# A change to a kernel

A Trainium2 kernel in Tile for eight cores. Each change is traced through the code before it is run; then its result is given, and at the end why.

## The inputs

From the reference program:

~~~python
D_MODEL = 1024
BATCH = 1
SEQ = 1024
DEPTH = 1
PLE_DIM = 256
HG_WIDTH = D_MODEL // 2
HG_KDIM = 128
HG_HEADS = HG_WIDTH // HG_KDIM
HG_VDIM = HG_WIDTH // HG_HEADS
HG_CHUNK = 64
FOX_WIDTH = D_MODEL // 2
FOX_HDIM = 64
FOX_HEADS = FOX_WIDTH // FOX_HDIM
FOX_BLOCK = 128
D_FF = 4 * D_MODEL
N_IN = 4 * HG_WIDTH + 3 * FOX_WIDTH + FOX_HEADS + 2 * D_MODEL
LN_EPS = 1e-5
RMS_EPS = 1e-6
DEEPNORM_ALPHA = (2.0 * DEPTH) ** 0.25
DEEPNORM_BETA = (8.0 * DEPTH) ** -0.25
kernel_name = "hybrid_hgrn2_fox_deepnorm_block"
_drawn_inputs = setup_float32
def setup_float32(seed: int = 0) -> dict:
    key = jax.random.key(0)
    ks = jax.random.split(key, 20)
    f32 = jnp.float32
    nrm = lambda k, shape, s: jax.random.normal(k, shape, f32) * s
    beta = DEEPNORM_BETA
    return {
        "x": nrm(ks[0], (BATCH, SEQ, D_MODEL), 1.0),
        "p": nrm(ks[1], (DEPTH, BATCH, SEQ, PLE_DIM), 1.0),
        "ln0_g": 1.0 + nrm(ks[2], (D_MODEL,), 0.02),
        "ln0_b": nrm(ks[3], (D_MODEL,), 0.02),
        "w_in": nrm(ks[4], (DEPTH, D_MODEL, N_IN), D_MODEL ** -0.5),
        "hg_lb": nrm(ks[5], (DEPTH + 1, HG_WIDTH), 1.0),
        "hg_norm_g": 1.0 + nrm(ks[6], (DEPTH, HG_WIDTH), 0.02),
        "fox_fb": jnp.linspace(1.0, 4.0, FOX_HEADS, dtype=f32)[None, :] + nrm(ks[7], (DEPTH, FOX_HEADS), 0.1),
        "w_a": nrm(ks[8], (DEPTH, HG_WIDTH, D_MODEL), beta * HG_WIDTH ** -0.5),
        "w_b": nrm(ks[9], (DEPTH, FOX_WIDTH, D_MODEL), beta * FOX_WIDTH ** -0.5),
        "w_o": nrm(ks[10], (DEPTH, D_MODEL, D_MODEL), beta * D_MODEL ** -0.5),
        "ln1_g": 1.0 + nrm(ks[11], (DEPTH, D_MODEL), 0.02),
        "ln1_b": nrm(ks[12], (DEPTH, D_MODEL), 0.02),
        "w_ff1": nrm(ks[13], (DEPTH, D_MODEL, D_FF), beta * D_MODEL ** -0.5),
        "w_ff2": nrm(ks[14], (DEPTH, D_FF, D_MODEL), beta * D_FF ** -0.5),
        "w_pg": nrm(ks[15], (DEPTH, D_MODEL, D_MODEL), D_MODEL ** -0.5),
        "w_p": nrm(ks[16], (DEPTH, PLE_DIM, D_MODEL), beta * PLE_DIM ** -0.5),
        "ln2_g": 1.0 + nrm(ks[17], (DEPTH, D_MODEL), 0.02),
        "ln2_b": nrm(ks[18], (DEPTH, D_MODEL), 0.02),
    }
def setup_float32(seed=0):
    import zlib
    import numpy as np
    out = dict(_drawn_inputs(seed))
    spreads = {}
    factors = {'ln0_g': 2.819,
     'ln0_b': 2.917,
     'hg_lb': 6.58,
     'hg_norm_g': 30.343,
     'ln1_g': 7.846,
     'ln1_b': 8.111,
     'ln2_g': 23.703,
     'ln2_b': 23.957,
     'fox_fb': 2.685,
     'w_pg': 3.901}
    for name, (base, spread) in spreads.items():
        noise = np.random.default_rng([zlib.crc32(name.encode()), seed]).standard_normal(out[name].shape)
        drawn = base * np.exp(spread * noise) if base else spread * noise
        out[name] = __import__('jax').numpy.asarray(drawn.astype(out[name].dtype))
    for name, factor in factors.items():
        out[name] = (out[name] * factor).astype(out[name].dtype)
    return out
def setup_inputs():
    return {k: jnp.asarray(v).astype(jnp.bfloat16) for k, v in setup_float32(0).items()}
~~~

## The kernel

This version passes the check below. Parts that the changes do not touch are left out, as marked.

~~~python
import contextlib
import numpy as np
import ml_dtypes
import concourse.bass as bass
import concourse.tile as tile
from concourse import mybir
F32 = mybir.dt.float32
BF = mybir.dt.bfloat16
U8 = mybir.dt.uint8
ALU = mybir.AluOpType
AF = mybir.ActivationFunctionType
X = mybir.AxisListType.X
ALPHA = 2.0 ** 0.25
GROUPS = [list(range(8))]
CHIP = ("core_a", "core_b", "hbm")
def input_shard_spec():
    return {
        "x": (None, CHIP, None),
        "p": (None, None, CHIP, None),
        "fox_fb": (None, CHIP),
        "hg_lb": (None, ("core_b", "hbm")),
        "hg_norm_g": (None, ("core_b", "hbm")),
    }
# ... lines 24 to 37 left out
    mats.append(np.eye(128, dtype=bool))
    cb = np.stack(mats, 1).astype(np.float32)
# ... lines 40 to 44 left out
    cb = np.concatenate([cb, extra], 1).astype(ml_dtypes.bfloat16)
# ... lines 46 to 57 left out
def kernel(tc, ins, outs):
    nc = tc.nc
    pid = nc.partition_id()
    E = mybir.EngineType
    with tc.manual_schedule(engines={E.PE, E.Activation, E.DVE, E.SP}):
        _kernel(tc, ins, outs, pid)
def _kernel(tc, ins, outs, pid):
# ... lines 65 to 76 left out
    def after(a, b, how=None):
        tc.add_manual_dep(a.ins, b.ins.name, how or Sync, reason="order")
    with contextlib.ExitStack() as st:
        P1 = st.enter_context(tc.sbuf_pool(name="p1", bufs=1))
        WB = st.enter_context(tc.sbuf_pool(name="wb", bufs=12))
        PS = st.enter_context(tc.psum_pool(name="ps", bufs=1))
        sa = contextlib.ExitStack()
        PA = sa.enter_context(tc.sbuf_pool(name="pa", bufs=1))
        BUFS = {"d": 2, "s": 1, "f": 2, "acc": 2, "g": 1}
        def psum(tag, dtype=F32):
            return PS.tile([128, 512 if dtype == F32 else 1024], dtype, name=tag, tag=tag, bufs=BUFS[tag])
        def wtile(n):
            t = WB.tile([128, 4096], BF, name="w8k", tag="w8k")
            return t[:].rearrange("p (k c) -> p k c", k=n)
        queued = []
        def fetch(dst, src, depth=2):
            d = nc.sync.dma_start(out=dst, in_=src)
            if len(queued) >= depth:
                after(d, queued[-depth])
            queued.append(d)
        def load(ap, n, t=None, depth=2):
            v = wtile(n) if t is None else t[:].rearrange("p (k c) -> p k c", k=n)
            r = ap.rearrange("(k p) c -> p k c", p=128)
            for a in range(2):
                ks = slice(a * n // 2, (a + 1) * n // 2)
                fetch(v[:, ks, :], r[:, ks, :], depth)
            return v
        def exchange(o, i, stream, **kw):
            with tc.collective(replica_groups=GROUPS, shared_outs=[o], sems=1, stream=stream) as cc:
                (recv,) = cc.sems
                inc = cc.remote_dma_broadcast_einops(o, i, remote_sem=recv, **kw)
                trig = cc.last_trigger
                cc.wait_inc(recv, inc, acquire=[o])
            return trig
        ngate = [0]
        def pool_marker(trig):
            t = P1.tile([1, 1], F32, name="mark%d" % ngate[0])
            ngate[0] += 1
            m = nc.gpsimd.memset(t[:], 0.0)
            after(m, trig, NoSync)
            return m
        xt = P1.tile([128, 1024], BF, name="xt", tag="xt")
        nc.sync.dma_start(out=xt[:], in_=ins["x"][0])
        idt = P1.tile([128, 128], BF, name="idt")
        nc.sync.dma_start(out=idt[:], in_=id_d[:, :])
        ident = idt[:]
        vrow = P1.tile([35, 128], BF, name="vrow")
# ... lines 124 to 127 left out
        fb = PA.tile([128, 1], BF, name="fb")
        nc.sync.dma_start(out=fb[:], in_=ins["fox_fb"][0:1, 0:1].to_broadcast([128, 1]))
        lbrow = PA.tile([128, 2, 128], BF, name="lbrow")
        nc.sync.dma_start(out=lbrow[:], in_=ins["hg_lb"][:, :].unsqueeze(0).to_broadcast([128, 2, 128]))
        wfx = PA.tile([128, 8, 193], BF, name="wfx")
# ... lines 133 to 142 left out
        def load_hg(j):
            return nc.sync.dma_start(
                out=whg[:, :, j, :],
                in_=w_in[0, :, bass.ds(head * 128 + j * 512, 128)].rearrange("(k p) c -> p k c", p=128),
            )
        eps6 = P1.tile([128, 1], F32, name="eps6")
        nc.vector.memset(eps6[:], 1e-6)
        mhalf = P1.tile([128, 1], F32, name="mhalf")
        nc.vector.memset(mhalf[:], -0.5)
        warm = P1.tile([128, 1], F32, name="warm")
        nc.scalar.activation(warm[:], eps6[:], AF.Sigmoid)
        def ln_stats(srcs, tag):
            stt = P1.tile([128, len(srcs), 6], F32, name="lnst" + tag)
            for i, s in enumerate(srcs):
                nc.vector.bn_stats(stt[:, i, :], s)
            mv = P1.tile([128, 2], F32, name="lnmv" + tag)
            nc.vector.bn_aggr(mv[:], stt[:])
            r = P1.tile([128, 3], F32, name="lnr" + tag)
            nc.vector.tensor_scalar(r[:, 0:1], mv[:, 1:2], 1e-5, None, ALU.add)
            nc.gpsimd.tensor_tensor(r[:, 1:2], r[:, 0:1], mhalf[:], ALU.pow)
            nc.vector.scalar_tensor_tensor(r[:, 2:3], mv[:, 0:1], -1.0, r[:, 1:2], ALU.mult, ALU.mult)
            return r[:, 1:2], r[:, 2:3]
        vcol = P1.tile([128, 35], F32, name="vcol")
        def transpose_affine(src, g, b, dst):
            pst = [psum("f", BF), psum("f", BF)]
            for k in range(8):
                kk = k % 4
                nc.tensor.transpose(pst[k // 4][:, kk * 128 : (kk + 1) * 128], src[:, k * 128 : (k + 1) * 128], ident)
            for k in range(4):
                sl = slice(k * 128, (k + 1) * 128)
                nc.scalar.activation(dst[:, k, :], pst[0][:, sl], AF.Identity, scale=vcol[:, g + k : g + k + 1], bias=vcol[:, b + k : b + k + 1])
                nc.vector.tensor_scalar(dst[:, 4 + k, :], pst[1][:, sl], vcol[:, g + 4 + k : g + 5 + k], vcol[:, b + 4 + k : b + 5 + k], ALU.mult, ALU.add)
        psv0 = psum("d", BF)
        nc.tensor.transpose(psv0[:, 0:35], vrow[:], ident[0:35, 0:35])
        rstd, nmr = ln_stats([xt[:, 0:512], xt[:, 512:1024]], "0")
        xn = P1.tile([128, 1024], BF, name="xn", tag="xn")
        nc.vector.tensor_scalar(xn[:, 512:1024], xt[:, 512:1024], rstd, nmr, ALU.mult, ALU.add)
        nc.scalar.activation(xn[:, 0:512], xt[:, 0:512], AF.Identity, scale=rstd, bias=nmr)
        nc.vector.tensor_copy(vcol[:], psv0[:, 0:35])
        hown = P1.tile([128, 8, 128], BF, name="hown")
        transpose_affine(xn, 0, 8, hown)
        hall = P1.tile([128, 8, 8, 128], BF, name="hall", tag="hall")
# ... lines 185 to 191 left out
        after(load_hg(1), mk)
        load_hg(0)
        load_hg(3)
        cf = PA.tile([128, 2, 128], F32, name="cf")
        nc.sync.dma_start(out=cf[:], in_=cf_d[:, :].rearrange("p (m c) -> p m c", m=2))
        cb = P1.tile([128, 15, 128], BF, name="cb")
# ... lines 198 to 200 left out
        mu8 = PA.tile([128, 6, 128], U8, name="mu8")
        nc.sync.dma_start(out=mu8[:], in_=mu_d[:, :].rearrange("p (m c) -> p m c", m=6))
        gww = WB.tile([128, 4096], BF, name="w8k", tag="w8k")
        gw = gww[:, 0:2048].rearrange("p (k c) -> p k c", k=8)
        wp = gww[:, 2048:4096].rearrange("p (k c) -> p k c", k=2)
        nc.sync.dma_start(out=gw, in_=w_in[0, :, bass.ds(pid * 256 + 3592, 256)].rearrange("(k p) c -> p k c", p=128))
        pt = PA.tile([128, 256], BF, name="pt")
        nc.sync.dma_start(out=pt[:], in_=ins["p"][0, 0])
        nc.sync.dma_start(out=wp, in_=ins["w_p"][0].rearrange("(k p) c -> p k c", p=128))
        hhalf = wtile(4).rearrange("p r (k t) -> p r k t", k=8)
        wa = load(ins["w_a"][0], 4)
        wb64 = P1.tile([64, 8, 1024], BF, name="wb64")
        for a in range(2):
            fetch(wb64[:, 4 * a : 4 * a + 4, :], ins["w_b"][0].rearrange("(k p) c -> p k c", p=64)[:, 4 * a : 4 * a + 4, :])
        wo = [load(ins["w_o"][0, :, c * 512 : (c + 1) * 512], 8) for c in range(2)]
        wf1 = [load(ins["w_ff1"][0, :, c * 512 : (c + 1) * 512], 8) for c in range(6)]
        lbd = PA.tile([128, 2, 128], F32, name="lbd")
        nc.vector.tensor_tensor(lbd[:, 0, :], lbrow[:, 0, :], lbrow[:, 1, :], ALU.subtract)
        lbc = PA.tile([128, 3], F32, name="lbc")
# ... lines 220 to 226 left out
        fbf = PA.tile([128, 1], F32, name="fbf")
        nc.vector.tensor_copy(fbf[:], fb[:])
        qa = PA.tile([128, 1024], BF, name="qa")
        ka = PA.tile([128, 1024], BF, name="ka")
        nc.gpsimd.memset(qa[64:96, :], 0.0)
        nc.gpsimd.memset(ka[64:96, :], 0.0)
        nc.gpsimd.memset(qa[64:67, :], 1.0)
        nc.gpsimd.memset(qa[96:128, :], 0.0)
        nc.gpsimd.memset(ka[96:128, :], 0.0)
        nc.gpsimd.memset(ka[96:99, :], 1.0)
        va = PA.tile([128, 8, 128], BF, name="va")
        nc.gpsimd.memset(va[:], 1.0)
        fxl = PA.tile([128, 8], F32, name="fxl")
        stall = PA.tile([128, 9, 128], BF, name="stall")
        nc.gpsimd.memset(stall[:, 0, :], 0.0)
# ... lines 242 to 245 left out
        for g in range(2):
            ps = psum("f")
            for r in range(4):
                for k in range(8):
                    nc.tensor.matmul(ps[:, r * 65 : r * 65 + 65], hall[:, g * 4 + r, k, :], wfx[:, k, 128:193], start=(k == 0), stop=(k == 7))
            psv = ps[:, 0:260].rearrange("p (r c) -> p r c", r=4)
            nc.vector.tensor_copy(fxl[:, g * 4 : g * 4 + 4], psv[:, :, 64])
            nc.scalar.copy(va[:, g * 4 : g * 4 + 4, 0:64], psv[:, :, 0:64])
        ps = psum("d")
# ... lines 255 to 257 left out
        lf = PA.tile([128, 4, 128], F32, name="lf")
        lff = lf[:].rearrange("p c k -> p (c k)")
# ... lines 260 to 265 left out
        sgf = PA.tile([128, 512], F32, name="sgf", tag="sg32", bufs=2)
        nc.scalar.activation(sgf[:], psf[:], AF.Sigmoid)
        kT = PA.tile([128, 512], BF, name="kT")
# ... lines 269 to 272 left out
        sgq = PA.tile([128, 512], F32, name="sgq", tag="sg32", bufs=2)
        nc.scalar.activation(sgq[:], psq[:], AF.Sigmoid)
        qT = PA.tile([128, 512], BF, name="qT")
# ... lines 276 to 279 left out
        sgg = PA.tile([128, 512], F32, name="sgg", tag="sg32", bufs=2)
        nc.scalar.activation(sgg[:], psg[:], AF.Sigmoid)
        og = PA.tile([128, 512], F32, name="og")
        nc.vector.scalar_tensor_tensor(og[:], psg[:], hngf, sgg[:], ALU.mult, ALU.mult)
        lh = PA.tile([128, 4, 128], BF, name="lh")
        ll = PA.tile([128, 4, 128], BF, name="ll")
        fsm = PA.tile([128, 6, 8], F32, name="fsm")
        nc.vector.tensor_scalar(fsm[:, 0, :], fxl[:], fbf[:], None, ALU.add)
        nc.vector.scalar_tensor_tensor(fsm[:, 1, :], fsm[:, 0, :], -1.0, fsm[:, 0, :], ALU.mult, ALU.max)
        nc.vector.tensor_scalar(fsm[:, 0, :], fsm[:, 0, :], 0.0, None, ALU.min)
        nc.vector.memset(fsm[:, 3, 0:1], 0.0)
        nc.vector.memset(fsm[:, 4, :], 1.0)
        nc.scalar.preload_act_table_set("natural_log_exp_and_others")
        nc.scalar.activation(lff, lff, AF.Ln)
        nc.scalar.copy(lh[:].rearrange("p c k -> p (c k)"), lff)
        nc.vector.tensor_tensor(ll[:], lf[:], lh[:], ALU.subtract)
        nc.scalar.activation(fsm[:, 1, :], fsm[:, 1, :], AF.Exp, scale=-1.0)
        nc.scalar.activation(fsm[:, 1, :], fsm[:, 1, :], AF.Ln, bias=1.0)
        nc.vector.tensor_tensor(fsm[:, 2, :], fsm[:, 1, :], fsm[:, 0, :], ALU.subtract)
        nc.vector.tensor_tensor_scan(fsm[:, 3, 1:8], fsm[:, 4, 0:7], fsm[:, 2, 0:7], 0.0, ALU.mult, ALU.add)
        for c in range(2):
            ps = psum("f")
            for k in range(8):
                nc.tensor.matmul(ps[:], wfx[:, k, 0:128], hall[:, c * 4 : c * 4 + 4, k, :], start=(k == 0), stop=(k == 7))
            nc.vector.tensor_copy(ka[0:64, c * 512 : (c + 1) * 512], ps[64:128, :])
            nc.scalar.activation(qa[0:64, c * 512 : (c + 1) * 512], ps[0:64, :], AF.Copy, scale=0.125)
        c3 = PA.tile([128, 8, 3], BF, name="c3")
        cr = PA.tile([128, 8], F32, name="cr")
        def fox_c():
            psc = psum("g")
            nc.tensor.matmul(psc[:, 0:8], cf[:, 0, :], fsm[:, 2, :], start=True, stop=False)
            nc.tensor.matmul(psc[:, 0:8], cf[:, 1, :], fsm[:, 3, :], start=False, stop=True)
            nc.vector.tensor_copy(c3[:, :, 0], psc[:, 0:8])
            nc.vector.tensor_tensor(cr[:], psc[:, 0:8], c3[:, :, 0], ALU.subtract)
            nc.vector.tensor_copy(c3[:, :, 1], cr[:])
            nc.vector.tensor_tensor(c3[:, :, 2], cr[:], c3[:, :, 1], ALU.subtract)
        def fox_crow(c):
            ps = psum("f")
            for b in range(4):
                nc.tensor.matmul(ps[0:3, b * 128 : (b + 1) * 128], c3[:, c * 4 + b, :], ident, start=True, stop=True)
            nc.scalar.copy(ka[64:67, c * 512 : (c + 1) * 512], ps[0:3, :])
        def halves(t, h):
            return t[:].rearrange("p (b two h) -> p b two h", two=2, h=h)
        etile = {}
        def D(name, terms):
            ps = psum("d")
            for c in range(4):
                mm = [(m, s, src) for (m, s) in terms[c] for src in (lh, ll)]
                for n, (m, s, src) in enumerate(mm):
                    nc.tensor.matmul(ps[:, c * 128 : (c + 1) * 128], src[:, s, :], cb[:, m, :], start=(n == 0), stop=(n == len(mm) - 1))
            e = PA.tile([128, 512], BF, name="E", tag="E", bufs=3)
            nc.scalar.activation(e[:], ps[:], AF.Exp)
            etile[name] = e
        TERMS = {lev: [[(lev, c)] for c in range(4)] for lev in range(7)}
# ... lines 334 to 337 left out
        SEQ = ["suf"] + list(range(7)) + ["l128", "l256", "pre"]
        ks = PA.tile([128, 512], BF, name="ks")
        kst = PA.tile([128, 4, 128], BF, name="kst")
        stt = PA.tile([128, 128], BF, name="stt")
        sT = PA.tile([128, 4, 128], BF, name="sT")
        s128 = PA.tile([128, 2, 128], BF, name="s128")
        s256 = PA.tile([128, 2, 256], BF, name="s256")
        qp = PA.tile([128, 512], BF, name="qp")
        hsel = PA.tile([128, 128], BF, name="hsel")
        vv = PA.tile([128, 4, 128], BF, name="vv")
        wt = {}
        def proj_v():
            psv = psum("g")
            for c in range(4):
                for k in range(8):
                    nc.tensor.matmul(psv[:, c * 128 : (c + 1) * 128], hhalf[:, c, k, :], whg[:, k, 2, :], start=(k == 0), stop=(k == 7))
            nc.scalar.copy(vv[:].rearrange("p c k -> p (c k)"), psv[:])
        def state():
            pst = psum("s", BF)
            for c in range(4):
                nc.tensor.transpose(pst[:, c * 128 : (c + 1) * 128], ks[:, c * 128 : (c + 1) * 128], ident)
            nc.vector.tensor_copy(kst[:].rearrange("p c k -> p (c k)"), pst[:, 0:512])
        def state2():
            pss = psum("s")
            for c in range(4):
                nc.tensor.matmul(pss[:, 0:128], kst[:, c, :], vv[:, c, :], start=(c == 0), stop=(c == 3))
            nc.vector.tensor_copy(stt[:], pss[:, 0:128])
            exchange(stall[:, 1:9, :], stt[:], "st", repeat="R p f -> S p R f")
        def diag():
            ps = psum("s")
            for c in range(4):
                sl = slice(c * 128, (c + 1) * 128)
                nc.tensor.matmul(ps[:, sl], kT[:, sl], qT[:, sl], start=True, stop=True)
            nc.vector.tensor_tensor(sT[:], ps[:].rearrange("p (c t) -> p c t", c=4), idt[:].unsqueeze(1).to_broadcast([128, 4, 128]), ALU.mult)
        def W(name):
            e = etile[name]
            if name == "suf":
                nc.vector.tensor_tensor(ks[:], e[:], kT[:], ALU.mult)
                return
            if name == "pre":
                nc.vector.tensor_tensor(qp[:], e[:], qT[:], ALU.mult)
                return
            h = {"l128": 128, "l256": 256}.get(name) or 1 << name
            w = PA.tile([128, 512], BF, name="W", tag="W", bufs=3)
            ev, wv, qv, kv = halves(e, h), halves(w, h), halves(qT, h), halves(kT, h)
            nc.gpsimd.tensor_tensor(wv[:, :, 0, :], ev[:, :, 0, :], kv[:, :, 0, :], ALU.mult)
            nc.vector.tensor_tensor(wv[:, :, 1, :], ev[:, :, 1, :], qv[:, :, 1, :], ALU.mult)
            wt[name] = w
        def S(name):
            if name == "suf":
                state()
                return
            if name == "pre":
                return
            w = wt[name]
            ps = psum("s")
            pv = ps[:].rearrange("p (c t) -> p c t", c=4)
            if name == "l128":
                for c in range(2):
                    nc.tensor.matmul(ps[:, c * 128 : (c + 1) * 128], w[:, c * 256 : c * 256 + 128], w[:, c * 256 + 128 : c * 256 + 256], start=True, stop=True)
                nc.vector.tensor_copy(s128[:].rearrange("p c t -> p (c t)"), ps[:, 0:256])
                return
            if name == "l256":
                for c in range(2):
                    nc.tensor.matmul(ps[:, c * 256 : (c + 1) * 256], w[:, c * 128 : (c + 1) * 128], w[:, 256:512], start=True, stop=True)
                nc.vector.tensor_copy(s256[:].rearrange("p c t -> p (c t)"), ps[:])
                return
            for c in range(4):
                sl = slice(c * 128, (c + 1) * 128)
                nc.tensor.matmul(ps[:, sl], w[:, sl], w[:, sl], start=True, stop=True)
            if name < 5:
                nc.vector.copy_predicated(sT[:], mu8[:, name : name + 1, :].to_broadcast([128, 4, 128]), pv)
            elif name == 5:
                for o in (0, 64):
                    nc.vector.tensor_copy(sT[o : o + 32, :, o + 32 : o + 64], pv[o : o + 32, :, o + 32 : o + 64])
            else:
                nc.vector.tensor_copy(sT[0:64, :, 64:128], pv[0:64, :, 64:128])
        mx = PA.tile([128, 8], F32, name="mx")
        m2 = PA.tile([128, 8, 2], BF, name="m2")
        mr = PA.tile([128, 8], F32, name="mr")
        ob = PA.tile([64, 8, 128], BF, name="ob")
        def FM(i):
            mm = PA.tile([128, 2], F32, name="mm", tag="mm", bufs=3)
# ... lines 421 to 430 left out
            if nch == 2:
                nc.vector.tensor_tensor(mx[:, i : i + 1], mm[:, 0:1], mm[:, 1:2], ALU.max)
        def FR(c):
            s4 = slice(4 * c, 4 * c + 4)
            nc.vector.tensor_scalar(m2[:, s4, 0], mx[:, s4], -1.0, None, ALU.mult)
            nc.vector.scalar_tensor_tensor(mr[:, s4], mx[:, s4], -1.0, m2[:, s4, 0], ALU.mult, ALU.subtract)
            nc.vector.tensor_copy(m2[:, s4, 1], mr[:, s4])
            ps = psum("f")
            for b in range(4):
                nc.tensor.matmul(ps[0:2, b * 128 : (b + 1) * 128], m2[:, 4 * c + b, :], ident, start=True, stop=True)
            nc.vector.tensor_copy(qa[96:98, c * 512 : (c + 1) * 512], ps[0:2, :])
        pts = {}
        po = {}
        def FE(c, j):
            if j == 0:
                po[c] = psum("acc")
            t0 = max(j * 128, c * 512)
            n = (c + 1) * 512 - t0
            ps = psum("f")
            dg = j >= 4 * c
            nc.tensor.matmul(ps[:, 0:n], ka[:, j * 128 : (j + 1) * 128], qa[:, t0 : t0 + n], start=True, stop=not dg)
            if dg:
                nc.tensor.matmul(ps[:, 0:128], ident, cb[:, 12, :], start=False, stop=True)
            p = PA.tile([128, 512], BF, name="PT", tag="PT", bufs=3)
            nc.scalar.activation(p[:, 0:n], ps[:, 0:n], AF.Exp)
            pts[c, j] = p, t0, n
            if j > 0:
                FA(c, j - 1)
        def FA(c, j):
            p, t0, n = pts[c, j]
            nc.tensor.matmul(po[c][:, t0 - c * 512 : 512], va[:, j, :], p[:, 0:n], start=(j == 0), stop=(j == 4 * c + 3))
        def FEND(c):
            FA(c, 4 * c + 3)
            rc = PA.tile([64, 512], F32, name="rc", tag="rc", bufs=2)
            nc.scalar.activation(rc[:], po[c][64:128, :], AF.Ln)
            nc.scalar.activation(rc[:], rc[:], AF.Exp, scale=-1.0)
            nc.vector.tensor_tensor(ob[:, 4 * c : 4 * c + 4, :].rearrange("p r t -> p (r t)"), po[c][0:64, :], rc[:], ALU.mult)
        gs = PA.tile([128, 8, 2, 128], BF, name="gs")
        gT = P1.tile([128, 16, 128], BF, name="gT")
        def G(n):
            i, c = n // 2, n % 2
            ps = psum("g")
            for k in range(8):
                nc.tensor.matmul(ps[:], gw[:, k, i * 128 : (i + 1) * 128], hall[:, c * 4 : c * 4 + 4, k, :], start=(k == 0), stop=(k == 7))
            nc.scalar.copy(gs[:, 4 * c : 4 * c + 4, i, :], ps[:].rearrange("p (r t) -> p r t", r=4))
            if n == 3:
                exchange(
                    gT[:].rearrange("p (r i) t -> p r (i t)", r=8),
                    gs[:].rearrange("p r i t -> p r (i t)"),
                    "ga",
                    rearrange="R P S F -> S P R F",
                )
        pp = P1.tile([128, 1024], BF, name="pp", tag="xn")
        ptT = PA.tile([128, 2, 128], BF, name="ptT")
        def PP(n):
            if n == 0:
                ps = psum("g", BF)
                for k in range(2):
                    nc.tensor.transpose(ps[:, k * 128 : (k + 1) * 128], pt[:, k * 128 : (k + 1) * 128], ident)
                nc.scalar.copy(ptT[:].rearrange("p k t -> p (k t)"), ps[:, 0:256])
                return
            c = n - 1
            ps = psum("g")
            for k in range(2):
                nc.tensor.matmul(ps[:], ptT[:, k, :], wp[:, k, c * 512 : (c + 1) * 512], start=(k == 0), stop=(k == 1))
            nc.scalar.copy(pp[:, c * 512 : (c + 1) * 512], ps[:])
# ... lines 497 to 503 left out
        fill = {
            0: [(FM, 0), (FM, 1)],
            1: [(state2,), (FM, 2), (FM, 3), (FR, 0)],
            2: [(G, 0), (FE, 0, 0), (FM, 4)],
            3: [(G, 1), (FE, 0, 1), (FM, 5)],
            4: [(G, 2), (FE, 0, 2), (FM, 6)],
            5: [(G, 3), (FE, 0, 3), (FM, 7), (FR, 1)],
            6: [(FEND, 0), (PP, 0), (FE, 1, 0), (FE, 1, 1)],
            7: [(FE, 1, 2), (PP, 1), (FE, 1, 3)],
            8: [(FE, 1, 4), (PP, 2), (FE, 1, 5)],
            9: [(FE, 1, 6), (FE, 1, 7)],
            10: [(FEND, 1)],
# ... lines 516 to 526 left out
        yb = P1.tile([64, 8, 128], BF, name="yb", tag="xt")
        exchange(yb[:], ob[:], "yb", rearrange="R P S F -> S P R F")
        slot = half * (head + 1)
# ... lines 530 to 538 left out
        osq = PA.tile([128, 512], BF, name="osq")
        nc.scalar.activation(osq[:], pso[:], AF.Square)
        psn = psum("d")
        nc.tensor.matmul(psn[:], ones_b, osq[:], start=True, stop=True)
        rr = PA.tile([128, 512], F32, name="rr")
        nc.scalar.activation(rr[:], psn[:], AF.Ln, scale=1.0 / 128, bias=eps6[:])
        nc.scalar.activation(rr[:], rr[:], AF.Exp, scale=-0.5)
        nc.vector.tensor_tensor(rr[:], rr[:], og[:], ALU.mult)
        ysend = PA.tile([128, 8, 128], BF, name="ysend")
# ... lines 548 to 550 left out
        ya = P1.tile([128, 8, 128], BF, name="ya")
        exchange(ya[:], ysend[:], "ya", rearrange="R P S F -> S P R F")
        sa.close()
        PB = st.enter_context(tc.sbuf_pool(name="pb", bufs=1, reuse_waits="tile"))
        def load2(ap):
            t = PB.tile([128, 4096], BF, name="wf2", tag="wf2", bufs=2)
            return load(ap, 4, t, 4)
        wf1 += [load(ins["w_ff1"][0, :, c * 512 : (c + 1) * 512], 8) for c in range(6, 8)]
        wf2 = [load2(ins["w_ff2"][0, c * 512 : (c + 1) * 512, :]) for c in range(2)]
        gb2 = PB.tile([128, 2, 1024], BF, name="gb2")
# ... lines 561 to 564 left out
        sg = PB.tile([128, 2048], BF, name="sgate")
        gTf = gT[:].rearrange("p b t -> p (b t)")
        for j in (2, 3, 0, 1):
            nc.scalar.activation(sg[:, j * 512 : (j + 1) * 512], gTf[:, j * 512 : (j + 1) * 512], AF.Sigmoid)
        yah = PB.tile([128, 4, 128], BF, name="yah")
        mgT = PB.tile([128, 8, 128], BF, name="mgT")
        tBs = []
        for c in range(2):
            psB = psum("f")
            for b in range(4):
                ch = slice((4 * c + b) * 128, (4 * c + b + 1) * 128)
                for k in range(8):
                    nc.tensor.matmul(psB[:, b * 128 : (b + 1) * 128], wb64[:, k, ch], yb[:, k, :], start=(k == 0), stop=(k == 7))
            tB = PB.tile([128, 512], BF, name="tB", tag="tB", bufs=2)
            nc.vector.tensor_tensor(tB[:], psB[:], sg[:, 1024 + c * 512 : 1024 + (c + 1) * 512], ALU.mult)
            tBs.append(tB)
        nc.vector.tensor_copy(yah[:].rearrange("p r t -> p (r t)"), ya[:].rearrange("p r t -> p (r t)")[:, bass.ds(half * 512, 512)])
        for c in range(2):
# ... lines 583 to 587 left out
            tA = PB.tile([128, 512], BF, name="tA", tag="tA", bufs=2)
            nc.vector.tensor_tensor(tA[:], psA[:], sg[:, c * 512 : (c + 1) * 512], ALU.mult)
            nc.vector.tensor_tensor(mgT[:, 4 * c : 4 * c + 4, :].rearrange("p k t -> p (k t)"), tA[:], tBs[c][:], ALU.add)
        def residual(ps, src, c, stop):
            for k in range(4):
                for a in (13, 14):
                    nc.tensor.matmul(ps[:, k * 128 : (k + 1) * 128], src[:, 4 * c + k, :], cb[:, a, :], start=False, stop=stop and a == 14 and k == 3)
        z = [psum("acc") for c in range(2)]
        for kh in range(2):
            for c in range(2):
                for k in range(4 * kh, 4 * kh + 4):
                    nc.tensor.matmul(z[c][:], mgT[:, k, :], wo[c][:, k, :], start=(k == 0), stop=False)
                if kh == 1:
                    residual(z[c], hown, c, True)
        rstd, nmr = ln_stats([z[0][:], z[1][:]], "1")
        h1n = PB.tile([128, 1024], BF, name="h1n")
        nc.scalar.activation(h1n[:, 0:512], z[0][:], AF.Identity, scale=rstd, bias=nmr)
        nc.vector.tensor_scalar(h1n[:, 512:1024], z[1][:], rstd, nmr, ALU.mult, ALU.add)
        h1T = PB.tile([128, 8, 128], BF, name="h1T")
        transpose_affine(h1n, 16, 24, h1T)
        ff = PB.tile([128, 32, 128], BF, name="ff")
        for g in range(8):
# ... lines 610 to 613 left out
            rl = PB.tile([128, 512], F32, name="rl", tag="rl", bufs=2)
            nc.scalar.activation(rl[:], ps[:], AF.Relu)
            nc.vector.tensor_tensor(ff[:, g * 4 : g * 4 + 4, :].rearrange("p f t -> p (f t)"), rl[:], ps[:], ALU.mult)
        ple = PB.tile([128, 1024], BF, name="ple")
        for c in range(2):
# ... lines 619 to 621 left out
            sp = PB.tile([128, 512], BF, name="sp", tag="sp", bufs=2)
            nc.scalar.activation(sp[:], ps[:], AF.Sigmoid)
            nc.vector.tensor_tensor(ple[:, c * 512 : (c + 1) * 512], sp[:], pp[:, c * 512 : (c + 1) * 512], ALU.mult)
        z2 = [psum("acc") for c in range(2)]
        def ff2(c, fk, last=False):
            nc.tensor.matmul(z2[c][:], ff[:, fk, :], wf2[fk // 4][:, fk % 4, c * 512 : (c + 1) * 512], start=(fk == 0), stop=last)
        for fk in range(24):
# ... lines 629 to 636 left out
        rstd, nmr = ln_stats([z2[0][:], z2[1][:]], "2")
        y = PB.tile([128, 1024], BF, name="y")
        yn = [PB.tile([128, 512], BF, name="yn", tag="yn", bufs=2) for c in range(2)]
        nc.scalar.activation(yn[1][:], z2[1][:], AF.Identity, scale=rstd, bias=nmr)
        nc.vector.tensor_scalar(yn[0][:], z2[0][:], rstd, nmr, ALU.mult, ALU.add)
        for c in range(2):
            cs = slice(c * 512, (c + 1) * 512)
            yg = PB.tile([128, 512], BF, name="yg", tag="yg", bufs=2)
            nc.vector.tensor_tensor(yg[:], yn[c][:], gb2[:, 0, cs], ALU.mult)
            nc.vector.tensor_tensor(y[:, cs], yg[:], gb2[:, 1, cs], ALU.add)
        yall = P1.tile([128, 8, 1024], BF, name="yall", tag="hall")
        exchange(yall[:], y[:], "yo", repeat="R p f -> S p R f")
        nc.sync.dma_start(out=out[0].rearrange("(r p) d -> p r d", p=128), in_=yall[:])
~~~

## The check

Each version is built for the chip and then run in the instruction-level simulator with its race detector on. The run must end, and the outputs must be finite and agree with the reference within bounds. A version can fail by a data race, a semaphore race, a deadlock, NaN or inf, wrong values, a read of memory that it has not written, or a refusal by the build. The simulator fills memory that was never written with NaN and refuses most reads of bytes that still belong to an earlier tile. Tile gives a tile its slot at its first write; tiles of one tag take their slots in the order in which the code first writes them, while other ready work may be reordered; a deadlock over slots is found when the kernel is built.

## Change 1, to the kernel above

~~~diff
--- before.py
+++ after.py
@@ -4,6 +4,11 @@
 import concourse.bass as bass
 import concourse.tile as tile
 from concourse import mybir
+from concourse.libnrt import (
+    PhysicalAddress,
+    get_dma_mask_from_physical,
+    logical_to_physical_core_id,
+)
 F32 = mybir.dt.float32
 BF = mybir.dt.bfloat16
 U8 = mybir.dt.uint8
@@ -78,7 +83,7 @@
         tc.add_manual_dep(a.ins, b.ins.name, how or Sync, reason="order")
     with contextlib.ExitStack() as st:
         P1 = st.enter_context(tc.sbuf_pool(name="p1", bufs=1))
-        WB = st.enter_context(tc.sbuf_pool(name="wb", bufs=12))
+        WB = st.enter_context(tc.sbuf_pool(name="wb", bufs=13))
         PS = st.enter_context(tc.psum_pool(name="ps", bufs=1))
         sa = contextlib.ExitStack()
         PA = sa.enter_context(tc.sbuf_pool(name="pa", bufs=1))
@@ -147,10 +152,11 @@
             )
         eps6 = P1.tile([128, 1], F32, name="eps6")
         nc.vector.memset(eps6[:], 1e-6)
-        mhalf = P1.tile([128, 1], F32, name="mhalf")
-        nc.vector.memset(mhalf[:], -0.5)
-        warm = P1.tile([128, 1], F32, name="warm")
-        nc.scalar.activation(warm[:], eps6[:], AF.Sigmoid)
+        eps5 = P1.tile([128, 1], F32, name="eps5")
+        nc.vector.memset(eps5[:], 1e-5)
+        lnexp = "natural_log_exp_and_others"
+        nc.scalar.preload_act_table_set(lnexp)
+        last_rstd = []
         def ln_stats(srcs, tag):
             stt = P1.tile([128, len(srcs), 6], F32, name="lnst" + tag)
             for i, s in enumerate(srcs):
@@ -158,8 +164,8 @@
             mv = P1.tile([128, 2], F32, name="lnmv" + tag)
             nc.vector.bn_aggr(mv[:], stt[:])
             r = P1.tile([128, 3], F32, name="lnr" + tag)
-            nc.vector.tensor_scalar(r[:, 0:1], mv[:, 1:2], 1e-5, None, ALU.add)
-            nc.gpsimd.tensor_tensor(r[:, 1:2], r[:, 0:1], mhalf[:], ALU.pow)
+            nc.scalar.activation(r[:, 0:1], mv[:, 1:2], AF.Ln, bias=eps5[:])
+            last_rstd.append(nc.scalar.activation(r[:, 1:2], r[:, 0:1], AF.Exp, scale=-0.5))
             nc.vector.scalar_tensor_tensor(r[:, 2:3], mv[:, 0:1], -1.0, r[:, 1:2], ALU.mult, ALU.mult)
             return r[:, 1:2], r[:, 2:3]
         vcol = P1.tile([128, 35], F32, name="vcol")
@@ -176,8 +182,8 @@
         nc.tensor.transpose(psv0[:, 0:35], vrow[:], ident[0:35, 0:35])
         rstd, nmr = ln_stats([xt[:, 0:512], xt[:, 512:1024]], "0")
         xn = P1.tile([128, 1024], BF, name="xn", tag="xn")
-        nc.vector.tensor_scalar(xn[:, 512:1024], xt[:, 512:1024], rstd, nmr, ALU.mult, ALU.add)
-        nc.scalar.activation(xn[:, 0:512], xt[:, 0:512], AF.Identity, scale=rstd, bias=nmr)
+        for c in range(2):
+            nc.vector.tensor_scalar(xn[:, c * 512 : (c + 1) * 512], xt[:, c * 512 : (c + 1) * 512], rstd, nmr, ALU.mult, ALU.add)
         nc.vector.tensor_copy(vcol[:], psv0[:, 0:35])
         hown = P1.tile([128, 8, 128], BF, name="hown")
         transpose_affine(xn, 0, 8, hown)
@@ -189,6 +195,11 @@
             repeat="R p f -> S p R f",
         )
         mk = pool_marker(ag)
+        def spin(n, tag="g"):
+            ps = psum(tag)
+            for _ in range(n):
+                nc.tensor.matmul(ps[:], ident, hown[:, 0:4, :], start=True, stop=True)
+        spin(12)
         after(load_hg(1), mk)
         load_hg(0)
         load_hg(3)
@@ -204,14 +215,12 @@
         gw = gww[:, 0:2048].rearrange("p (k c) -> p k c", k=8)
         wp = gww[:, 2048:4096].rearrange("p (k c) -> p k c", k=2)
         nc.sync.dma_start(out=gw, in_=w_in[0, :, bass.ds(pid * 256 + 3592, 256)].rearrange("(k p) c -> p k c", p=128))
-        pt = PA.tile([128, 256], BF, name="pt")
+        pt = P1.tile([128, 256], BF, name="pt")
         nc.sync.dma_start(out=pt[:], in_=ins["p"][0, 0])
         nc.sync.dma_start(out=wp, in_=ins["w_p"][0].rearrange("(k p) c -> p k c", p=128))
         hhalf = wtile(4).rearrange("p r (k t) -> p r k t", k=8)
         wa = load(ins["w_a"][0], 4)
-        wb64 = P1.tile([64, 8, 1024], BF, name="wb64")
-        for a in range(2):
-            fetch(wb64[:, 4 * a : 4 * a + 4, :], ins["w_b"][0].rearrange("(k p) c -> p k c", p=64)[:, 4 * a : 4 * a + 4, :])
+        wb = load(ins["w_b"][0], 4)
         wo = [load(ins["w_o"][0, :, c * 512 : (c + 1) * 512], 8) for c in range(2)]
         wf1 = [load(ins["w_ff1"][0, :, c * 512 : (c + 1) * 512], 8) for c in range(6)]
         lbd = PA.tile([128, 2, 128], F32, name="lbd")
@@ -228,29 +237,29 @@
         nc.vector.tensor_copy(fbf[:], fb[:])
         qa = PA.tile([128, 1024], BF, name="qa")
         ka = PA.tile([128, 1024], BF, name="ka")
-        nc.gpsimd.memset(qa[64:96, :], 0.0)
-        nc.gpsimd.memset(ka[64:96, :], 0.0)
-        nc.gpsimd.memset(qa[64:67, :], 1.0)
-        nc.gpsimd.memset(qa[96:128, :], 0.0)
-        nc.gpsimd.memset(ka[96:128, :], 0.0)
-        nc.gpsimd.memset(ka[96:99, :], 1.0)
         va = PA.tile([128, 8, 128], BF, name="va")
-        nc.gpsimd.memset(va[:], 1.0)
         fxl = PA.tile([128, 8], F32, name="fxl")
         stall = PA.tile([128, 9, 128], BF, name="stall")
-        nc.gpsimd.memset(stall[:, 0, :], 0.0)
+        m0 = nc.gpsimd.memset(qa[64:96, :], 0.0)
+        after(m0, last_rstd[0])
+        with tc.issue_after(m0.ins):
+            nc.gpsimd.memset(ka[64:96, :], 0.0)
+            nc.gpsimd.memset(qa[64:67, :], 1.0)
+            nc.gpsimd.memset(qa[96:128, :], 0.0)
+            nc.gpsimd.memset(ka[96:128, :], 0.0)
+            nc.gpsimd.memset(ka[96:99, :], 1.0)
+            nc.gpsimd.memset(va[:], 1.0)
+            nc.gpsimd.memset(stall[:, 0, :], 0.0)
         nc.vector.tensor_copy(
             hhalf.rearrange("p r k t -> p (r k t)"),
             hall[:].rearrange("p r k t -> p (r k t)")[:, bass.ds(half * 4096, 4096)],
         )
-        for g in range(2):
+        for c in range(2):
             ps = psum("f")
-            for r in range(4):
-                for k in range(8):
-                    nc.tensor.matmul(ps[:, r * 65 : r * 65 + 65], hall[:, g * 4 + r, k, :], wfx[:, k, 128:193], start=(k == 0), stop=(k == 7))
-            psv = ps[:, 0:260].rearrange("p (r c) -> p r c", r=4)
-            nc.vector.tensor_copy(fxl[:, g * 4 : g * 4 + 4], psv[:, :, 64])
-            nc.scalar.copy(va[:, g * 4 : g * 4 + 4, 0:64], psv[:, :, 0:64])
+            for k in range(8):
+                nc.tensor.matmul(ps[:], wfx[:, k, 0:128], hall[:, c * 4 : c * 4 + 4, k, :], start=(k == 0), stop=(k == 7))
+            nc.vector.tensor_copy(ka[0:64, c * 512 : (c + 1) * 512], ps[64:128, :])
+            nc.scalar.activation(qa[0:64, c * 512 : (c + 1) * 512], ps[0:64, :], AF.Copy, scale=0.125)
         ps = psum("d")
         for c in range(4):
             for k in range(8):
@@ -281,28 +290,27 @@
         nc.scalar.activation(sgg[:], psg[:], AF.Sigmoid)
         og = PA.tile([128, 512], F32, name="og")
         nc.vector.scalar_tensor_tensor(og[:], psg[:], hngf, sgg[:], ALU.mult, ALU.mult)
+        for g in range(2):
+            ps = psum("f")
+            for r in range(4):
+                for k in range(8):
+                    nc.tensor.matmul(ps[:, r * 65 : r * 65 + 65], hall[:, g * 4 + r, k, :], wfx[:, k, 128:193], start=(k == 0), stop=(k == 7))
+            psv = ps[:, 0:260].rearrange("p (r c) -> p r c", r=4)
+            nc.vector.tensor_copy(fxl[:, g * 4 : g * 4 + 4], psv[:, :, 64])
+            nc.scalar.copy(va[:, g * 4 : g * 4 + 4, 0:64], psv[:, :, 0:64])
         lh = PA.tile([128, 4, 128], BF, name="lh")
-        ll = PA.tile([128, 4, 128], BF, name="ll")
         fsm = PA.tile([128, 6, 8], F32, name="fsm")
+        nc.scalar.preload_act_table_set(lnexp)
+        nc.scalar.activation(lh[:].rearrange("p c k -> p (c k)"), lff, AF.Ln)
         nc.vector.tensor_scalar(fsm[:, 0, :], fxl[:], fbf[:], None, ALU.add)
         nc.vector.scalar_tensor_tensor(fsm[:, 1, :], fsm[:, 0, :], -1.0, fsm[:, 0, :], ALU.mult, ALU.max)
         nc.vector.tensor_scalar(fsm[:, 0, :], fsm[:, 0, :], 0.0, None, ALU.min)
         nc.vector.memset(fsm[:, 3, 0:1], 0.0)
         nc.vector.memset(fsm[:, 4, :], 1.0)
-        nc.scalar.preload_act_table_set("natural_log_exp_and_others")
-        nc.scalar.activation(lff, lff, AF.Ln)
-        nc.scalar.copy(lh[:].rearrange("p c k -> p (c k)"), lff)
-        nc.vector.tensor_tensor(ll[:], lf[:], lh[:], ALU.subtract)
         nc.scalar.activation(fsm[:, 1, :], fsm[:, 1, :], AF.Exp, scale=-1.0)
         nc.scalar.activation(fsm[:, 1, :], fsm[:, 1, :], AF.Ln, bias=1.0)
         nc.vector.tensor_tensor(fsm[:, 2, :], fsm[:, 1, :], fsm[:, 0, :], ALU.subtract)
         nc.vector.tensor_tensor_scan(fsm[:, 3, 1:8], fsm[:, 4, 0:7], fsm[:, 2, 0:7], 0.0, ALU.mult, ALU.add)
-        for c in range(2):
-            ps = psum("f")
-            for k in range(8):
-                nc.tensor.matmul(ps[:], wfx[:, k, 0:128], hall[:, c * 4 : c * 4 + 4, k, :], start=(k == 0), stop=(k == 7))
-            nc.vector.tensor_copy(ka[0:64, c * 512 : (c + 1) * 512], ps[64:128, :])
-            nc.scalar.activation(qa[0:64, c * 512 : (c + 1) * 512], ps[0:64, :], AF.Copy, scale=0.125)
         c3 = PA.tile([128, 8, 3], BF, name="c3")
         cr = PA.tile([128, 8], F32, name="cr")
         def fox_c():
@@ -324,10 +332,10 @@
         def D(name, terms):
             ps = psum("d")
             for c in range(4):
-                mm = [(m, s, src) for (m, s) in terms[c] for src in (lh, ll)]
-                for n, (m, s, src) in enumerate(mm):
-                    nc.tensor.matmul(ps[:, c * 128 : (c + 1) * 128], src[:, s, :], cb[:, m, :], start=(n == 0), stop=(n == len(mm) - 1))
-            e = PA.tile([128, 512], BF, name="E", tag="E", bufs=3)
+                mm = terms[c]
+                for n, (m, s) in enumerate(mm):
+                    nc.tensor.matmul(ps[:, c * 128 : (c + 1) * 128], lh[:, s, :], cb[:, m, :], start=(n == 0), stop=(n == len(mm) - 1))
+            e = PA.tile([128, 512], BF, name="E", tag="E", bufs=4)
             nc.scalar.activation(e[:], ps[:], AF.Exp)
             etile[name] = e
         TERMS = {lev: [[(lev, c)] for c in range(4)] for lev in range(7)}
@@ -467,13 +475,17 @@
             nc.vector.tensor_tensor(ob[:, 4 * c : 4 * c + 4, :].rearrange("p r t -> p (r t)"), po[c][0:64, :], rc[:], ALU.mult)
         gs = PA.tile([128, 8, 2, 128], BF, name="gs")
         gT = P1.tile([128, 16, 128], BF, name="gT")
+        gps = {}
         def G(n):
-            i, c = n // 2, n % 2
-            ps = psum("g")
-            for k in range(8):
+            i, c, h = n // 4, n // 2 % 2, n % 2
+            if h == 0:
+                gps[0] = psum("g")
+            ps = gps[0]
+            for k in range(4 * h, 4 * h + 4):
                 nc.tensor.matmul(ps[:], gw[:, k, i * 128 : (i + 1) * 128], hall[:, c * 4 : c * 4 + 4, k, :], start=(k == 0), stop=(k == 7))
-            nc.scalar.copy(gs[:, 4 * c : 4 * c + 4, i, :], ps[:].rearrange("p (r t) -> p r t", r=4))
-            if n == 3:
+            if h == 1:
+                nc.scalar.copy(gs[:, 4 * c : 4 * c + 4, i, :], ps[:].rearrange("p (r t) -> p r t", r=4))
+            if n == 7:
                 exchange(
                     gT[:].rearrange("p (r i) t -> p r (i t)", r=8),
                     gs[:].rearrange("p r i t -> p r (i t)"),
@@ -481,7 +493,7 @@
                     rearrange="R P S F -> S P R F",
                 )
         pp = P1.tile([128, 1024], BF, name="pp", tag="xn")
-        ptT = PA.tile([128, 2, 128], BF, name="ptT")
+        ptT = P1.tile([128, 2, 128], BF, name="ptT")
         def PP(n):
             if n == 0:
                 ps = psum("g", BF)
@@ -502,17 +514,17 @@
         fox_crow(1)
         diag()
         fill = {
-            0: [(FM, 0), (FM, 1)],
-            1: [(state2,), (FM, 2), (FM, 3), (FR, 0)],
-            2: [(G, 0), (FE, 0, 0), (FM, 4)],
-            3: [(G, 1), (FE, 0, 1), (FM, 5)],
-            4: [(G, 2), (FE, 0, 2), (FM, 6)],
-            5: [(G, 3), (FE, 0, 3), (FM, 7), (FR, 1)],
-            6: [(FEND, 0), (PP, 0), (FE, 1, 0), (FE, 1, 1)],
-            7: [(FE, 1, 2), (PP, 1), (FE, 1, 3)],
-            8: [(FE, 1, 4), (PP, 2), (FE, 1, 5)],
-            9: [(FE, 1, 6), (FE, 1, 7)],
-            10: [(FEND, 1)],
+            0: [(FM, 0), (G, 0)],
+            1: [(state2,), (FM, 1), (G, 1)],
+            2: [(FM, 2), (G, 2)],
+            3: [(FM, 3), (G, 3), (FR, 0)],
+            4: [(FE, 0, 0), (G, 4), (FM, 4)],
+            5: [(FE, 0, 1), (G, 5), (FM, 5)],
+            6: [(FE, 0, 2), (G, 6), (FM, 6)],
+            7: [(FE, 0, 3), (G, 7), (FM, 7)],
+            8: [(FEND, 0), (FR, 1)],
+            9: [(FE, 1, 0), (FE, 1, 1)],
+            10: [(FE, 1, 2)],
         }
         for n, name in enumerate(SEQ):
             W(name)
@@ -524,8 +536,6 @@
             S(name)
             for x in f[len(f) // 2 :]:
                 x[0](*x[1:])
-        yb = P1.tile([64, 8, 128], BF, name="yb", tag="xt")
-        exchange(yb[:], ob[:], "yb", rearrange="R P S F -> S P R F")
         slot = half * (head + 1)
         nc.vector.tensor_copy(hsel[:], stall[:].rearrange("p r v -> p (r v)")[:, bass.ds(slot * 128, 128)])
         pso = psum("acc")
@@ -538,6 +548,8 @@
             nc.tensor.matmul(pso[:, 256:512], vv[:, c, :], s256[:, c, :], start=False, stop=(c == 1))
         osq = PA.tile([128, 512], BF, name="osq")
         nc.scalar.activation(osq[:], pso[:], AF.Square)
+        FE(1, 3)
+        FE(1, 4)
         psn = psum("d")
         nc.tensor.matmul(psn[:], ones_b, osq[:], start=True, stop=True)
         rr = PA.tile([128, 512], F32, name="rr")
@@ -550,6 +562,20 @@
         nc.vector.tensor_copy(yv[:, 512:1024], yv[:, 0:512])
         ya = P1.tile([128, 8, 128], BF, name="ya")
         exchange(ya[:], ysend[:], "ya", rearrange="R P S F -> S P R F")
+        FE(1, 5)
+        FE(1, 6)
+        FE(1, 7)
+        FEND(1)
+        yb = P1.tile([128, 8, 128], BF, name="yb", tag="xt")
+        exchange(yb[0:64], ob[:], "yb", rearrange="R P S F -> S P R F")
+        def residual(ps, src, c, first):
+            for k in range(4):
+                for a in (13, 14):
+                    nc.tensor.matmul(ps[:, k * 128 : (k + 1) * 128], src[:, 4 * c + k, :], cb[:, a, :], start=first and a == 13 and k == 0, stop=False)
+        spin(4)
+        z = [psum("acc") for c in range(2)]
+        for c in range(2):
+            residual(z[c], hown, c, True)
         sa.close()
         PB = st.enter_context(tc.sbuf_pool(name="pb", bufs=1, reuse_waits="tile"))
         def load2(ap):
@@ -566,19 +592,11 @@
         gTf = gT[:].rearrange("p b t -> p (b t)")
         for j in (2, 3, 0, 1):
             nc.scalar.activation(sg[:, j * 512 : (j + 1) * 512], gTf[:, j * 512 : (j + 1) * 512], AF.Sigmoid)
+        nc.scalar.preload_act_table_set(lnexp)
         yah = PB.tile([128, 4, 128], BF, name="yah")
         mgT = PB.tile([128, 8, 128], BF, name="mgT")
-        tBs = []
-        for c in range(2):
-            psB = psum("f")
-            for b in range(4):
-                ch = slice((4 * c + b) * 128, (4 * c + b + 1) * 128)
-                for k in range(8):
-                    nc.tensor.matmul(psB[:, b * 128 : (b + 1) * 128], wb64[:, k, ch], yb[:, k, :], start=(k == 0), stop=(k == 7))
-            tB = PB.tile([128, 512], BF, name="tB", tag="tB", bufs=2)
-            nc.vector.tensor_tensor(tB[:], psB[:], sg[:, 1024 + c * 512 : 1024 + (c + 1) * 512], ALU.mult)
-            tBs.append(tB)
         nc.vector.tensor_copy(yah[:].rearrange("p r t -> p (r t)"), ya[:].rearrange("p r t -> p (r t)")[:, bass.ds(half * 512, 512)])
+        tAs = []
         for c in range(2):
             psA = psum("d")
             for b in range(4):
@@ -587,18 +605,26 @@
                     nc.tensor.matmul(psA[:, b * 128 : (b + 1) * 128], wa[:, k, ch], yah[:, k, :], start=(k == 0), stop=(k == 3))
             tA = PB.tile([128, 512], BF, name="tA", tag="tA", bufs=2)
             nc.vector.tensor_tensor(tA[:], psA[:], sg[:, c * 512 : (c + 1) * 512], ALU.mult)
-            nc.vector.tensor_tensor(mgT[:, 4 * c : 4 * c + 4, :].rearrange("p k t -> p (k t)"), tA[:], tBs[c][:], ALU.add)
-        def residual(ps, src, c, stop):
-            for k in range(4):
-                for a in (13, 14):
-                    nc.tensor.matmul(ps[:, k * 128 : (k + 1) * 128], src[:, 4 * c + k, :], cb[:, a, :], start=False, stop=stop and a == 14 and k == 3)
-        z = [psum("acc") for c in range(2)]
+            tAs.append(tA)
+        ypair = yb[:].rearrange("p (j two) t -> p j two t", two=2)
+        nc.vector.tensor_copy(ypair[64:128, :, 0, :], ypair[0:64, :, 1, :])
+        for c in range(2):
+            psB = psum("f")
+            for b in range(4):
+                ch = slice((4 * c + b) * 128, (4 * c + b + 1) * 128)
+                for k in range(4):
+                    nc.tensor.matmul(psB[:, b * 128 : (b + 1) * 128], wb[:, k, ch], ypair[:, k, 0, :], start=(k == 0), stop=(k == 3))
+            tB = PB.tile([128, 512], BF, name="tB", tag="tB", bufs=2)
+            nc.vector.tensor_tensor(tB[:], psB[:], sg[:, 1024 + c * 512 : 1024 + (c + 1) * 512], ALU.mult)
+            nc.vector.tensor_tensor(mgT[:, 4 * c : 4 * c + 4, :].rearrange("p k t -> p (k t)"), tAs[c][:], tB[:], ALU.add)
         for kh in range(2):
             for c in range(2):
                 for k in range(4 * kh, 4 * kh + 4):
-                    nc.tensor.matmul(z[c][:], mgT[:, k, :], wo[c][:, k, :], start=(k == 0), stop=False)
-                if kh == 1:
-                    residual(z[c], hown, c, True)
+                    nc.tensor.matmul(z[c][:], mgT[:, k, :], wo[c][:, k, :], start=False, stop=(k == 7))
+        PP(0)
+        PP(1)
+        PP(2)
+        spin(6)
         rstd, nmr = ln_stats([z[0][:], z[1][:]], "1")
         h1n = PB.tile([128, 1024], BF, name="h1n")
         nc.scalar.activation(h1n[:, 0:512], z[0][:], AF.Identity, scale=rstd, bias=nmr)
@@ -622,6 +648,7 @@
             sp = PB.tile([128, 512], BF, name="sp", tag="sp", bufs=2)
             nc.scalar.activation(sp[:], ps[:], AF.Sigmoid)
             nc.vector.tensor_tensor(ple[:, c * 512 : (c + 1) * 512], sp[:], pp[:, c * 512 : (c + 1) * 512], ALU.mult)
+        nc.scalar.preload_act_table_set(lnexp)
         z2 = [psum("acc") for c in range(2)]
         def ff2(c, fk, last=False):
             nc.tensor.matmul(z2[c][:], ff[:, fk, :], wf2[fk // 4][:, fk % 4, c * 512 : (c + 1) * 512], start=(fk == 0), stop=last)
@@ -635,15 +662,34 @@
             for fk in range(24, 32):
                 ff2(c, fk, fk == 31)
         rstd, nmr = ln_stats([z2[0][:], z2[1][:]], "2")
-        y = PB.tile([128, 1024], BF, name="y")
         yn = [PB.tile([128, 512], BF, name="yn", tag="yn", bufs=2) for c in range(2)]
         nc.scalar.activation(yn[1][:], z2[1][:], AF.Identity, scale=rstd, bias=nmr)
         nc.vector.tensor_scalar(yn[0][:], z2[0][:], rstd, nmr, ALU.mult, ALU.add)
+        y = [PB.tile([128, 512], BF, name="y", tag="y", bufs=2) for c in range(2)]
         for c in range(2):
             cs = slice(c * 512, (c + 1) * 512)
             yg = PB.tile([128, 512], BF, name="yg", tag="yg", bufs=2)
             nc.vector.tensor_tensor(yg[:], yn[c][:], gb2[:, 0, cs], ALU.mult)
-            nc.vector.tensor_tensor(y[:, cs], yg[:], gb2[:, 1, cs], ALU.add)
-        yall = P1.tile([128, 8, 1024], BF, name="yall", tag="hall")
-        exchange(yall[:], y[:], "yo", repeat="R p f -> S p R f")
-        nc.sync.dma_start(out=out[0].rearrange("(r p) d -> p r d", p=128), in_=yall[:])
+            nc.vector.tensor_tensor(y[c][:], yg[:], gb2[:, 1, cs], ALU.add)
+        yall = P1.tile([128, 2, 8, 512], BF, name="yall", tag="hall")
+        with tc.collective(replica_groups=GROUPS, shared_outs=[yall[:]], sems=2, stream="yo") as cc:
+            for arm in tc.SwitchCoreId([mybir.EngineType.Pool]):
+                me = arm.logical % 8
+                to = logical_to_physical_core_id(arm.logical - me, arm.node_id_4)
+                pa = PhysicalAddress.from_phys(to, node_id=arm.node_id_4)
+                mask = get_dma_mask_from_physical(arm.pa.phys, to)
+                for c in range(2):
+                    cc.remote_dma(yall[:, c, me, :], y[c][:], remote_sem=cc.sems[c], pid=pa.pnc, routing_id=pa.rid, dma_engine_mask=mask)
+                if me == 0:
+                    inc = 0
+                    for r in range(8):
+                        fr = logical_to_physical_core_id(arm.logical + r, arm.node_id_4)
+                        inc += bin(get_dma_mask_from_physical(fr, to)).count("1")
+                    for c in range(2):
+                        cc.wait_inc(cc.sems[c], inc, acquire=[yall[:, c]])
+        with tc.If(pid == 0):
+            for c in range(2):
+                nc.sync.dma_start(
+                out=out[0].rearrange("(r p) d -> p r d", p=128)[:, :, c * 512 : (c + 1) * 512],
+                in_=yall[:, c],
+            )
~~~

### Trace

1. The diff, in its order.
   - Imports: three routing helpers.
   - `WB` goes from 12 to 13 slots.
   - `mhalf` and `warm` go; `eps5`, a table preload and `last_rstd` come. `ln_stats` moves its power from Pool to Ln and Exp on ScalarE.
   - `xn`: both halves on VectorE.
   - `spin`: matmuls into tag `g`.
   - `pt` and `ptT` move from `PA` to `P1`; `wb64` becomes `wb` in tag `w8k`.
   - The Pool memsets are put behind `last_rstd[0]`.
   - The q/k projection and the v/gate projection trade places.
   - `ll` goes, and `D` uses `lh` alone. `E` has 4 slots.
   - `G` is cut into halves that share one bank.
   - `fill` is rearranged, and `FE(1,3..7)` and `FEND(1)` move behind the loop.
   - `yb` gets 128 partitions. The residual now opens `z`, and `PP` and `spin(6)` follow `z`.
   - `y` becomes two tiles. The last all-gather becomes a gather on core 0, which alone stores.

2. SBUF. `wb64` gave back 8*1024*2 = 16 KiB, `WB` takes 8 KiB more, and `E` adds 1 KiB against 1 KiB from `ll`. `pt` and `ptT` (1 KiB) change pool. The total falls.

3. `ln_stats`. `r[:, 0:1]` is Ln(var + 1e-5) with `bias=eps5[:]`, written by a memset before it. `r[:, 1:2]` is Exp(-0.5 * that), the same rstd. ScalarE writes fp32 in SBUF, and VectorE reads it under Tile's wait. Are tables right when Sigmoid follows? The Trainium skill's ScalarE page says that a back-end pass puts a load before each activation that needs one. The passing code also ran Sigmoid after its Ln preload. Closed.

4. `spin`. `psum("g")` gives one bank; 12 matmuls with `start=True` write it and nothing reads it. The operands `ident` and `hown[:, 0:4, :]` are written before it. One engine writes one bank in order, so there is no collision.

5. Pool memsets. `after(m0, last_rstd[0])` waits on a ScalarE instruction that needs no later Pool work, so there is no cycle. The overlapping memsets (`qa[64:96]`, then `qa[64:67]`) keep their order through `issue_after` and the tile history. `ka[0:64]` and `qa[0:64]` touch other partitions. `va[:, :, 0:64]` is still copied after the memset in program order.

6. `D` without `ll`. A bf16 log has relative error up to 2^-8. A decay exp(-S) then errs by about S*exp(-S)*2^-8 at worst, at most 0.4*0.004, or 0.0016. `E` is bf16 itself. Every visible consumer of `lf` after Ln was `lh` or `ll`. Small.

7. Does `G` hold its bank across another user of `g`? `G(0)` takes it in fill 0 and `G(1)` closes it in fill 1; between are `state2` (tag `s`), `W`, `D` (tag `d`), `S` (tag `s`) and `FM(1)`. Pairs 2/3, 4/5 and 6/7 have `FM`, `FR` (`f`) and `FE` (`f`, `acc`) between them. The allocation in `FM` is left out, and is not guessed at. `proj_v` and `fox_c` also use `g`; no printed fill entry calls them. Indices: n=1 gives i=0, c=0; n=3 gives i=0, c=1; n=5 gives i=1, c=0; n=7 gives i=1, c=1. All four quarters of `gs` are written before the exchange at n=7.

8. Fox order. `FR(0)` in fill 3 has `FM` 0 to 3 before it, and `FE(0,0)` comes in fill 4. `FM(7)` is in fill 7, `FR(1)` in 8 and `FE(1,0)` in 9. `FEND(0)` in 8 follows `FE(0,3)` in 7. `FE(1,2)` is in 10, then 3 and 4, then 5, 6 and 7, then `FEND(1)`. Each `FA(1, j-1)` comes one `FE` later, so at most two `PT` tiles of three are live.

9. Tag `acc`, two banks. First writes: `po[0]`, `po[1]`, `pso`, `z[0]`, `z[1]`. `pso` takes the bank that `FEND(0)` freed; its last visible reader is at `osq` (the output lines are left out). `z[0]` follows it, and `z[1]` follows `FEND(1)`, which comes earlier in code. No cycle.

10. Does the residual start `z` correctly? `start=first and a == 13 and k == 0` is one matmul on 128 columns. The Trainium skill's PSUM page says that `first_mm` clears the bits of the whole bank over the written quadrants; with M=128 that is all four. Columns of k=1 to 3 at a=13 therefore overwrite, and a=14 adds. All 8 `wo` matmuls then add onto 512 columns with `start=False`. The sum equals the old one.
    The call for `z2` is left out; the fourth argument changed from `stop` to `first`. `ff2(c, fk, fk == 31)` follows it and stops the group, so a False there would fit both meanings. Not settled by printed lines.

11. `yb` and `wb`. The exchange fills partitions 0-63 for 8 heads. `ypair[64:128, :, 0, :]` takes `ypair[0:64, :, 1, :]`: one SBUF input, 64 partitions from 64, and disjoint bytes. The matmul for k reads heads 2k and 2k+1 in partitions 0-63 and 64-127. `wb[:, k, ch]` holds rows k*128 to k*128+127 in the same order. All 128 partitions are written before that read. The slot is 8*128*2 = 2 KiB, as `xt` had.

12. `PP` after `sa.close()`. It reads `pt`, `ptT` (`P1`) and `wp` in the `gww` slot. Visible `w8k` order: `gww`, `hhalf`, `wa`, `wb`, `wo` twice and `wf1` six times make 12; `wf1[6]` is 13 and `wf1[7]` needs a freed slot. Could SP stall on `gww` in a cycle? `PP(2)` stands behind the matmuls into `z` in PE's fixed order, hence behind `mgT`, `wa`, `wb` and `wo`; these three weights are loaded earlier on SP. `wf1[7]` is needed only after `PP(2)`. `hhalf` is also free by then. No cycle in printed lines.

13. The last gather. `me = arm.logical % 8`; core `me` writes `yall[:, c, me, :]` on the group's core 0, so eight disjoint 1 KiB rows per c. Semaphore c is fed only by half c, and core 0 waits for the sum of `popcount` of eight masks, built with the same function as each sender's mask. An early half of c=1 cannot meet the wait for c=0. `y[c]` has two slots, each written before its send. `acquire=[yall[:, c]]` links the wait to core 0's store. The `hall` slot's old readers end before, and `tc.collective` takes `shared_outs` as it did for `yall` before.
    The store covers `[:, :, 0:512]` and `[:, :, 512:1024]` over r: 128 x 8 x 512 on both sides. The `If` encloses both DMAs.

14. Do cores 1 to 7 owe an output? Before, every core stored all of `out`; now seven store nothing. If their copies were compared, they would hold unwritten memory. How the check collects `out` is not printed, and no visible line decides it.

15. Weighing. No printed line yields a race, cycle or unwritten read. The riskiest new access is the read of `yall` on core 0, closed by `cc.wait_inc(cc.sems[c], inc, acquire=[yall[:, c]])` with one semaphore per half. What remains is the store by core 0 alone, the bank tag in `FM` and the left-out `residual` call. The forecast is a pass, with the missing outputs of the other cores as the main doubt.

Verdict before the run: it passes the check (chance of passing: 75 in 100).

### Result

The version passed the check.

## Why change 1 passed

A near version deadlocked:

~~~text
concourse.bass_interp.DeadlockException: Deadlock detected!
Tile yall_1580 (needed by I-1582, InstRemoteDMABroadcastHostgenTriggerAnt from kernel.py::667) is waiting for a slot of tag 'hall' of pool 'p1' (bufs=1); all of that tag's slots are held by hall_174.
Tile w8k_210 (needed by I-265, InstTensorCopy from kernel.py::247) is waiting for a slot of tag 'w8k' (without tag= or offset=, a tile's tag is its name) of pool 'wb' (bufs=12); all of that tag's slots are held by w8k_135, w8k_205, w8k_211, w8k_214, w8k_217, w8k_220, w8k_223, w8k_226, w8k_229, w8k_232, w8k_235, w8k_238.
[cut]
~~~

From that version to this one (the hunks that bear on the fault; 8 others are left out):

~~~diff
--- before.py
+++ after.py
@@ -84,5 +84,5 @@
     with contextlib.ExitStack() as st:
         P1 = st.enter_context(tc.sbuf_pool(name="p1", bufs=1))
-        WB = st.enter_context(tc.sbuf_pool(name="wb", bufs=12))
+        WB = st.enter_context(tc.sbuf_pool(name="wb", bufs=13))
         PS = st.enter_context(tc.psum_pool(name="ps", bufs=1))
         sa = contextlib.ExitStack()
~~~

The place that could break is tag `w8k`. A tile takes its slot at its first write, and tiles of a tag are first written in code order; that rule is the check's own. `hhalf` is declared early, but its first write is the `tensor_copy` out of `hall`, which stands after every early load. The change moves `w_b` into this tag with `wb = load(ins["w_b"][0], 4)`, so one more tile is first written before `hhalf`.

The near version kept `bufs=12`. Its message names `w8k_210`, needed by `I-265`, an `InstTensorCopy`: `hhalf`. The twelve holders are `w8k_135`, `w8k_205` and ten loads from `w8k_211` to `w8k_238`. By order they are likely `whg` (its allocation is left out), `gww`, `wa`, `wb`, two `wo` and six `wf1`. None can be freed: `proj_v` reads `whg` together with `hhalf`, and the others have readers further on in PE's order, which `manual_schedule` fixes behind the matmuls that read `hhalf`. `yall_1580` waiting on `hall_174` is a consequence, since that copy still has to read `hall`.

`bufs=13` gives `hhalf` the thirteenth slot. In the passing kernel before the change `wb64` lay in `P1`, so eleven tiles preceded `hhalf` and twelve slots sufficed.

On a chip. No chip run of this version is shown, and a pass in the simulator leaves that open.

The trace in hindsight. The forecast was right, but the slot argument was miscounted. Step 12 is false: "`gww`, `hhalf`, `wa`, `wb`, `wo` twice and `wf1` six times make 12; `wf1[6]` is 13". In first-write order twelve tiles, one more than its list without `hhalf`, precede `hhalf`, which is 13th; `wf1[6]` is 14th. Step 7 is false in "Pairs 2/3, 4/5 and 6/7 have `FM`, `FR` (`f`)": `FR(0)` follows `G(3)` and `FR(1)` is in fill 8, so no pair holds one.

Step 15 named `yall` as the riskiest access and left out the slot count. Steps 7, 9, 10 and 12 rested partly on left-out lines. The pass settles for this check the doubts over `FM`, the `residual` call for `z2` and core 0 storing alone.

To carry over. When a load moves into a shared tag, list that tag's tiles by first write rather than by the `tile()` call. Count a tile that is declared early but written late, such as `hhalf`, after the loads that stand before its first write.
